# A change to a kernel

A Trainium2 kernel in Tile. Each change is traced through the code before it is run; then its result is given, and at the end why.

## The inputs

From the reference program:

~~~python
D_MODEL = 1024
BATCH = 1
SEQ = 128
DEPTH = 2
DEC_BATCH = 1
DEC_SEQ = 256
PAST_LEN = 128
GRID_W = 64
HEAD_DIM = 64
MIX_W = D_MODEL
A_W = MIX_W // 4
B_W = MIX_W // 2
C_W = MIX_W // 4
A_HEADS = A_W // HEAD_DIM
B_HEADS = B_W // HEAD_DIM
B_KV = B_HEADS // 4
B_GROUP = B_HEADS // B_KV
C_HEADS = C_W // HEAD_DIM
LORA_W = 64
LORA_A = 64
LORA_G = 128
RW_W = 3 * A_W + LORA_W + LORA_A + LORA_G
AT_W = B_W + 2 * B_KV * HEAD_DIM
DN_W = 4 * C_W + 4 * C_HEADS
PROJ_W = RW_W + AT_W + DN_W
WINDOW = 128
BLOCK = 128
CHUNK = 64
CONV_K = 5
ROPE_BASE = 10000.0
ROT_HALF = HEAD_DIM // 2
ROT_PAIRS = ROT_HALF // 2
D_FF = 2816
N_MOD = 9
EPS = 1e-6
LNX_EPS = 64e-5
ATTN_SCALE = HEAD_DIM ** -0.5
NEG_INF = -1e30
kernel_name = 'hybrid_dit_rwkv7_swa_gdn_step'
~~~

The reference program's inputs, by name, type and shape:

~~~text
x_prompt: float32 [1, 128, 1024]
x_sample: float32 [1, 256, 1024]
cache_attn_k: float32 [1, 2, 128, 2, 64]
cache_attn_v: float32 [1, 2, 128, 2, 64]
state_rwkv: float32 [1, 2, 2, 4, 64, 64]
state_delta: float32 [1, 2, 2, 4, 64, 64]
c: float32 [1, 1024]
c_ctx: float32 [1024]
norm_w: float32 [2, 3, 1024]
ada_w: float32 [2, 1024, 9216]
ada_b: float32 [2, 9216]
ffn_w_in: float32 [2, 2, 1024, 5632]
ffn_w_out: float32 [2, 2, 2816, 1024]
w_in: float32 [2, 1024, 2832]
w_out: float32 [2, 1024, 1024]
rwkv_mu: float32 [2, 1024]
rwkv_w0: float32 [2, 2, 256]
rwkv_w2: float32 [2, 2, 64, 256]
rwkv_a0: float32 [2, 2, 256]
rwkv_a2: float32 [2, 2, 64, 256]
rwkv_g2: float32 [2, 128, 256]
rwkv_kk: float32 [2, 256]
rwkv_ka: float32 [2, 256]
rwkv_rk: float32 [2, 256]
rwkv_lnx_w: float32 [2, 256]
rwkv_lnx_b: float32 [2, 256]
attn_sink: float32 [2, 8]
dn_conv: float32 [2, 5, 768]
dn_A_log: float32 [2, 2, 4]
dn_dt_bias: float32 [2, 2, 4]
dn_norm_w: float32 [2, 64]
final_norm_w: float32 [1024]
~~~

## The kernel

This version passes the check below. Parts that the changes do not touch are left out, as marked.

~~~python
from contextlib import ExitStack, contextmanager
import heapq
import numpy as np
import concourse.bass as bass
import concourse.tile as tile
from concourse import mybir
from concourse._compat import with_exitstack
F32 = mybir.dt.float32
F32R = mybir.dt.float32r
BF16 = mybir.dt.bfloat16
I32 = mybir.dt.int32
AF = mybir.ActivationFunctionType
ALU = mybir.AluOpType
AX = mybir.AxisListType
P = 128
DM = 1024
KT = 8
# ... lines 18 to 20 left out
TOK = 384
# ... lines 22 to 32 left out
ROOM = {"kA": "h", "kS": "h", "vt": "h", "pt": "h", "ev": "h", "w0b": "h", "lora": "h", "yb": "r"}
TUNE = {'near': (-1.0, -1.0), 'ahead': 8000.0, 'ahead2': 8000.0, 'finish': 5000.0, 'clock': True, 'dummy': 53.5, 'd1': 3600.0, 'd2': 7000.0}
BIAS = {"ada02": -100000.0, "ada03": -100000.0, "ada04": -100000.0, "ada05": -100000.0, "ada06": -100000.0,
    "ada11": -100000.0, "ada12": -100000.0, "ada13": -100000.0, "ada14": -100000.0, "ada15": -100000.0,
    "ada16": -100000.0, "ada17": -100000.0, "ada18": -100000.0, "attn0.1": 500.0, "attn2.0": 3000.0,
    "attn2.1": 22600.0, "gates.0": 12700.0, "inv0.0": -16400.0, "inv0.1": -22600.0, "inv1.1": -9500.0,
# ... lines 39 to 45 stand in the diff
    c = {}
    c["ident"] = np.eye(P)
    c["sel16"] = u % 32 == np.arange(16)[None, :]
    c["ones_mean"] = np.full((P, P), 1.0 / DM)
    c["blk"] = (u // 64) == (t // 64)
    c["blkm"] = c["blk"] / 64.0
# ... lines 52 to 56 left out
    c["le"] = u <= t
# ... lines 58 to 62 left out
    pos = np.arange(256)
# ... lines 64 to 75 left out
_COFF = {}
_n = 0
for _k, _v in _C.items():
    _COFF[_k] = (_n, _v.shape[1])
    _n += _v.shape[1]
_CW = _n
_CKEEP = _COFF["aplace"][0]
# ... lines 83 to 103 left out
class View:
# ... lines 105 to 110 left out
    def rearrange(self, s, **kw):
        return self._step(lambda a: a.rearrange(s, **kw))
    def to_broadcast(self, shape):
        return self._step(lambda a: a.to_broadcast(shape))
    def partition_broadcast(self, n):
        return self._step(lambda a: a.partition_broadcast(n))
    def bitcast(self, dt):
        return self._step(lambda a: a.bitcast(dt))
# ... lines 119 to 138 left out
class Op:
    __slots__ = ("eng", "meth", "args", "kw", "cost", "lat", "preds", "succs", "bufs", "idx", "cp", "need", "ready",
                 "start", "end", "tset", "label", "group", "seed", "filler", "follows", "pos", "held", "stall", "dma", "alts", "done",
                 "name", "real", "parts", "seq", "lead", "mode", "out", "port")
class _Eng:
    def __init__(self, rec, name):
        self.rec, self.name = rec, name
    def __getattr__(self, meth):
# ... lines 147 to 152 stand in the diff
    AF.Ln: "natural_log_exp_and_others",
    AF.Exp: "natural_log_exp_and_others",
# ... lines 155 to 158 left out
class Recorder:
# ... lines 160 to 162 left out
        self.layer, self.label, self.group, self.seed, self.filler, self.after, self.lead = "", "", None, False, False, (), 0.0
# ... lines 164 to 175 left out
    def tile(self, tag, shape, dtype=F32, name=None):
        b = Buf(self, tag, shape, dtype, f"{name or tag}_{len(self.bufs)}")
        self.bufs.append(b)
        return b.view()
    @contextmanager
    def chain(self):
        self.parts = []
        yield
        parts, self.parts = self.parts, None
        self.add("tensor", "chain", (), {}, parts)
    def add(self, eng, meth, args, kw, parts=None):
# ... lines 187 to 197 left out
        for _, args, kw in op.parts:
# ... lines 199 to 249 left out
    def copy(self, out, in_, pool=True):
        c = [("scalar", "copy", dict(out=out, in_=in_)), ("vector", "tensor_copy", dict(out=out, in_=in_))]
        if pool and in_.buf.tag not in PSUM:
            c.append(("gpsimd", "tensor_copy", dict(out=out, in_=in_)))
        return self.any(*c)
    def scale(self, out, in_, s):
        return self.any(
            ("scalar", "activation", dict(out=out, in_=in_, func=AF.Copy, scale=s)),
            ("vector", "tensor_scalar", dict(out=out, in0=in_, scalar1=s, scalar2=None, op0=ALU.mult)),
        )
    def negate(self, out, in_):
        return self.any(
            ("scalar", "activation", dict(out=out, in_=in_, func=AF.Copy, scale=-1.0)),
            ("vector", "tensor_scalar", dict(out=out, in0=in_, scalar1=-1.0, scalar2=None, op0=ALU.mult)),
        )
    def tt(self, out, in0, in1, op):
        kw = dict(out=out, in0=in0, in1=in1, op=op)
        return self.any(("vector", "tensor_tensor", kw), ("gpsimd", "tensor_tensor", kw))
    def stt(self, **kw):
        return self.vector.scalar_tensor_tensor(**kw)
    def fill(self, out, v):
        return self.any(*[(e, "memset", dict(ap=out, constant=v)) for e in ("gpsimd", "vector")])
    def product(self, m, a, kw):
# ... lines 273 to 281 left out
        rows, wide = up(k), up(mm)
        if dt == F32R:
            rows = wide = P
# ... lines 285 to 296 left out
    def stream(self, t, seq, tiles, speed, mode=None):
        end = t
        for c, full, cells, _, shape, load in seq:
            if shape != mode:
                if mode is not None:
                    t = max([t] + tiles) + SWITCH + load
                mode = shape
# ... lines 304 to 309 left out
    def estimate(self, op):
        _, a, kw = op.parts[0] if op.eng == "tensor" else (0, op.args, op.kw)
# ... lines 312 to 314 left out
        ps = any(v.buf.tag in PSUM for v in views)
# ... lines 316 to 370 left out
    def order(self):
# ... lines 372 to 397 left out
        pos = 0.0
# ... lines 399 to 408 left out
        for tag, t in tags.items():
# ... lines 410 to 419 left out
            t.free, t.live, t.wait = [(0.0, i) for i in range(t.n)], set(), []
# ... lines 421 to 438 left out
        free = dict.fromkeys(engs, 0.0)
# ... lines 440 to 442 left out
        def enter(op):
            if op.lead > 0 or op.pos <= work + (self.ahead2 if op.follows else self.ahead):
# ... lines 445 to 447 left out
            else:
                heapq.heappush(gated, (op.pos - (self.ahead2 if op.follows else self.ahead), op.idx))
        def turn(e, kind, t):
            x = port["gpsimd" if e == "vector" else "vector"] if kind else (0.0, 0.0)
            if kind == 1:
# ... lines 453 to 459 stand in the diff
            if op.need == 0:
                enter(op)
        while len(out) < len(ops):
            progress = False
            for t in tags.values():
                if t.wait and t.free and (stuck or min(t.free)[0] <= now):
# ... lines 466 to 472 left out
            for e in engs:
# ... lines 474 to 479 left out
                while avail[e]:
# ... lines 481 to 493 left out
                    if not ok:
                        t.wait.append((*item, e))
# ... lines 496 to 534 left out
                if e == "tensor" and self.clock and self.dummy and past:
                    while now >= (win + 1) * TICK:
                        win, warm, busy, over = win + 1, busy >= COLS, over, 0.0
                    while past and past[0][0] < now - TICK:
                        dens -= past.pop(0)[1]
                    c = self.dummy if pick is None else ops[pick[1]].cost
                    left = dens + (0.0 if pick is None else ops[pick[1]].held)
                    for x in past:
                        if x[0] > now + c - TICK:
                            break
                        left -= x[1]
                    if left < (self.d2 if pick is None else self.d1):
                        if pick is not None:
                            heapq.heappush(avail[e], pick)
# ... lines 549 to 556 stand in the diff
                        heapq.heappush(wake, free[e])
                        progress = True
# ... lines 559 to 565 left out
                for b in op.bufs:
                    if b.slot is None:
                        t = tags[b.tag]
                        x = min(t.free)
                        t.free.remove(x)
# ... lines 571 to 577 left out
                if e == "tensor":
# ... lines 579 to 582 left out
                    mode = op.out
# ... lines 584 to 613 left out
                for b in op.bufs:
                    b.left -= 1
                    b.last = max(b.last, op.end + op.lat)
                    if b.left == 0:
# ... lines 618 to 620 left out
                        heapq.heappush(wake, b.last)
# ... lines 622 to 627 left out
            if not progress:
                while wake and wake[0] <= now:
# ... lines 630 to 632 left out
                    continue
                if not wake:
# ... lines 635 to 646 stand in the diff
            ps = self.pools[1].tile([P, 512], F32, name="idle_ps")[:]
# ... lines 648 to 654 stand in the diff
                    pool = self.pools[1] if b.tag in PSUM else self.pools[2] if b.tag.startswith("dram") else self.pools[0]
                    b.real = pool.tile(b.shape, b.dtype, tag=f"{b.tag}_{b.slot}", name=b.name)[:]
# ... lines 657 to 661 left out
            for meth, args, kw in op.parts if op.eng == "tensor" else [(op.meth, op.args, op.kw)]:
                ins = getattr(getattr(self.nc, op.eng), meth)(*[fix(x) for x in args], **{k: fix(x) for k, x in kw.items()})
                op.name.append(getattr(getattr(ins, "ins", ins), "name", None))
# ... lines 665 to 669 left out
def hybrid_step(ctx: ExitStack, tc: tile.TileContext, ins, outs, dbg=None, depth=DEPTH):
    dbg = dbg or {}
    I = ins
# ... lines 673 to 679 left out
    def u2(name, dt=F32):
        return ut(name, dt)[:, 0:2 * TOK].rearrange("p (t c) -> p t c", t=2)
    def tt(name, w=TOK, dt=F32):
        return nc.tile("t", [P, w], dt, name)
    def bank(name="ps"):
        return nc.tile("ps", [P, 512], F32, name)
    def small(name, shape, dt=F32):
        return nc.tile(name, shape, dt, name)
# ... lines 688 to 695 left out
    cst = small("cst", [P, _CKEEP])
# ... lines 697 to 702 left out
    def C(name):
        o, w = _COFF[name]
        return cst[:, o:o + w]
    ident = C("ident")
# ... lines 707 to 738 left out
        ps = bank("aps")
# ... lines 740 to 780 left out
        ps = bank("aps3")
# ... lines 782 to 806 left out
        sc = nc.tile("dram_ada", [4, 2, DM], F32, "adas")
# ... lines 808 to 813 left out
        ps = bank("aps2")
# ... lines 815 to 817 left out
    def scaled(l, n, k):
        x = cur.xs[k] = nc.tile("u", [P, 2 * NC2], F32R, "xs")
        hi, lo = x[:, 0:NC2], x[:, NC2:2 * NC2]
# ... lines 821 to 838 left out
        ps = bank("rps")
# ... lines 840 to 843 left out
    def split_w(raw, nk, w=P):
        hi = nc.tile("w", [P, KT, P], F32R, "whi")
        lo = nc.tile("w", [P, KT, P], F32R, "wlo")
        nc.scalar.copy(out=hi[:, 0:nk, 0:w], in_=raw[:, 0:nk, 0:w])
# ... lines 848 to 853 left out
    def mm3(ps, wc, k, a, n, first, last, m=P):
        hi, lo = wc
        ah, al = a[:, 0:n], a[:, n:2 * n]
        nc.tensor.matmul(ps, lhsT=hi[:, k, 0:m], rhs=ah, start=first, stop=False)
        nc.tensor.matmul(ps, lhsT=hi[:, k, 0:m], rhs=al, start=False, stop=False)
        nc.tensor.matmul(ps, lhsT=lo[:, k, 0:m], rhs=ah, start=False, stop=last)
    def normed(wc, ps, m=P):
# ... lines 861 to 870 left out
    def ffn(l, f, nxt, side):
# ... lines 872 to 875 left out
        for t in range(NH):
# ... lines 877 to 884 left out
            s4 = nc.tile("s4", [P, 4], F32, "s4")
# ... lines 886 to 909 left out
    def turned(k):
        if k == 0:
            cur.yt = [[ut("yt")[:, 0:512] for _ in range(3)] for _ in range(2)]
        xw = tt("xw")
        nc.scale(xw, xT[:, k, :], V("final_w", k))
        ps = bank("yps")
        for t in range(3):
            nc.tensor.transpose(ps[:, t * P:(t + 1) * P], xw[:, t * P:(t + 1) * P], ident)
        for t in range(3):
            nc.copy(cur.yt[k // 4][t][:, (k % 4) * P:(k % 4 + 1) * P], ps[:, t * P:(t + 1) * P])
    def nxt_norm(l, n):
        def f(k):
            if l < depth:
                scaled(l, n, k)
            else:
# ... lines 925 to 930 stand in the diff
        prj = [None] * 14
        def new_prj(i):
            x = ut("prj")
            for j in range(2):
                for a, b in ((0, 2), (130, 132), (388, 390)):
                    nc.fill(x[:, j * PADW + a:j * PADW + b], 0.0)
                prj[i + j] = x[:, j * PADW:(j + 1) * PADW]
        def evac(ps, dst):
            s4 = nc.tile("s4", [P, 4], F32, "s4")
            nc.scalar.copy(out=s4[:, 0:2], in_=ps[:, TOK:NC2])
            gt = tt("pg")
            nc.vector.tensor_tensor(out=gt, in0=ps[:, 0:TOK], in1=rstd, op=ALU.mult)
            for g, (a, b) in enumerate(GRP):
# ... lines 944 to 949 left out
        two = lambda x: [x[:, a:b] for a, b in GRP]
# ... lines 951 to 996 left out
        def unit(dst, src, scale_in, post):
# ... lines 998 to 1000 left out
            nc.tensor.matmul(ps[:, 0:TOK], lhsT=C("blk"), rhs=sq, start=True, stop=True)
            rin = tt("urin")
            nc.scalar.activation(out=rin, in_=ps[:, 0:TOK], func=AF.Ln, bias=eps_t)
            nc.scalar.activation(out=rin, in_=rin, func=AF.Exp, scale=-0.5)
            nc.stt(out=dst, in0=src, scalar=post, in1=rin, op0=ALU.mult, op1=ALU.mult)
        tok = [None] * 3
        def token_major(i, src):
            x = u2("tok").rearrange("p t c -> p (t c)")
            tok[i] = [x[:, b * 256:(b + 1) * 256] for b in range(3)]
            for b in range(3):
                ps = bank("tokp")
                for t in range(2):
                    nc.tensor.transpose(ps[:, t * P:(t + 1) * P], src[:, t, b * P:(b + 1) * P], ident)
                nc.copy(tok[i][b], ps[:, 0:256])
        bonus = u2("bonus")
# ... lines 1016 to 1022 stand in the diff
        def whole(s1, m):
            x = s1[4 * m:4 * m + 24].rearrange("(m c) x -> m (c x)", c=4)[:, 0:P * P]
            return x.rearrange("m (p q) -> p m q", p=P)
        def new_l(S, kind, d, name="L"):
            S.L[d][kind] = ut(name)[:, 0:768].rearrange("p (m c) -> p m c", m=6)
        def put_l(S, kind, d, t):
            if kind not in zs:
                zs[kind] = nc.tile("dram_s1", [96, 32 * P + 32], F32, "s1")
            nc.sync.dma_start(out=whole(zs[kind], (d * 2 + t) * 6), in_=S.L[d][kind])
        def rwkv_pre(t):
            nc.label = f"preR{t}"
            S = st[t]
# ... lines 1035 to 1040 left out
            S.mid = nc.tile("mid", [P, 2, 2, 3], F32, "mid")
            S.step = nc.tile("step", [P, 2], F32, "step")
            kds = []
            for d in range(2):
# ... lines 1045 to 1067 left out
                first, last = (0, 128) if d == 0 else (128, 0)
# ... lines 1069 to 1088 left out
            nc.tensor.matmul(ps[:, 0:TOK], lhsT=C("blk"), rhs=bq, start=True, stop=True)
            nc.vector.tensor_tensor(out=bonus[:, t, :], in0=ps[:, 0:TOK], in1=sh[4 + t], op=ALU.mult)
        def delta_pre(t):
# ... lines 1092 to 1096 left out
            S.gam = nc.tile("gam", [P, 2, 3], F32, "gam")
# ... lines 1098 to 1150 left out
        def stage_inv(kind):
# ... lines 1152 to 1162 left out
            for c in range(31, 0, -1):
                w = 32 - c
                p3 = pr[:, 0:c * w].rearrange("q (a b) -> q a b", a=c)
                nc.tt(p3, R[:, 0:c, c:c + 1].to_broadcast([112, c, w]), Z[:, c:c + 1, c:32].to_broadcast([112, c, w]), ALU.mult)
                nc.tt(Z[:, 0:c, c:32], Z[:, 0:c, c:32], p3, ALU.subtract)
            nc.copy(ZT, Z.rearrange("q r t -> q t r"))
            zc[kind] = [nc.tile("b", [P, 24, 32], F32, nm) for nm in ("Zc", "ZTc")]
            for src, dst, nm in zip((Z, ZT), zc[kind], ("dram_s2", "dram_s3")):
# ... lines 1171 to 1173 left out
                nc.sync.dma_start(out=dst, in_=s2.rearrange("m q t -> q m t"))
        def stage_lev(kind):
# ... lines 1176 to 1183 stand in the diff
                    M = slice((d * 2 + t) * 6, (d * 2 + t) * 6 + 6)
                    nc.sync.dma_start(out=L, in_=whole(zs[kind], M.start))
                    Zc, ZTc = (x[:, M, :] for x in zc[kind])
                    Y = S.Y[d][kind] = ut("Y")[:, 0:768].rearrange("p (m c) -> p m c", m=6)
                    A = tt("A").rearrange("p (m c) -> p m c", m=6)
                    nc.fill(Y, 0.0)
                    nc.fill(A, 0.0)
                    for c in range(4):
                        q = slice(32 * c, 32 * c + 32)
                        a = slice(32 * (c % 2), 32 * (c % 2) + 32)
# ... lines 1194 to 1245 stand in the diff
        s0 = small("s0", [P, 2, 2, 2, 64])
        nc.sync.dma_start(out=s0, in_=I["states"][l])
        srn = small("srn", [P, 2, 2, 64])
        def zero_bank(ps):
            ps.buf.free_order = True
# ... lines 1251 to 1389 stand in the diff
            nc.copy(x[:, 0:TOK], y, pool=False)
            nc.tt(x[:, TOK:2 * TOK], y, x[:, 0:TOK], ALU.subtract)
        def blk_mean(src):
            ps = bank("bm")
            nc.tensor.matmul(ps[:, 0:TOK], lhsT=C("blkm"), rhs=src, start=True, stop=True)
            return ps[:, 0:TOK]
        def rsq(ps, eps):
            rin = tt("rsq")
            nc.scalar.activation(out=rin, in_=ps, func=AF.Ln, bias=eps)
            nc.scalar.activation(out=rin, in_=rin, func=AF.Exp, scale=-0.5)
            return rin
        def out_rwkv(t, po):
# ... lines 1402 to 1424 left out
        vt = ut("vt")[:, 0:512].rearrange("p (b c) -> p b c", b=4)
# ... lines 1426 to 1445 left out
        def attn(b):
# ... lines 1447 to 1450 left out
            for kv in range(2):
# ... lines 1452 to 1454 left out
                step = 4 if b == 0 else 2
                for g0 in range(0, 4, step):
                    mxs = nc.tile("mxs", [P, 4, step], F32, "mxs")
# ... lines 1458 to 1491 left out
            for q in range(w // P):
                pts = []
                for pe in pes:
                    ps = bank("ptp")
                    for g in range(4):
                        nc.tensor.transpose(ps[:, blkc(g)], pe[g][:, blkc(q)], ident)
                    pts.append(ut("pt")[:, 0:512])
                    nc.copy(pts[-1], ps)
                with nc.chain():
                    for kv, pt in enumerate(pts):
                        nc.tensor.matmul(pv[half(kv), :], lhsT=vt[:, 0 if b == 0 else 1 + q, half(kv)], rhs=pt, start=(q == 0), stop=(q == w // P - 1))
            p3 = pv.rearrange("p (g c) -> p g c", g=4)
            for q in range(2):
                nc.scalar.copy(out=yb[q][:, :, blkc(b)], in_=p3[:, 2 * q:2 * q + 2, :])
        def scan(t, step, out, name):
# ... lines 1507 to 1514 stand in the diff
            rwkv_pre(t)
        stage_inv(0)
        nc.label = "prD"
        cop = [u2("co") for _ in range(3)]
# ... lines 1519 to 1539 left out
        ps = bank("pab")
# ... lines 1541 to 1551 left out
        ps = bank("abp")
        for b in range(3):
            nc.tensor.matmul(ps[:, b * 16:(b + 1) * 16], lhsT=abT[:, b * P:(b + 1) * P], rhs=C("sel16"), start=True, stop=True)
        ab = small("ab", [P, 3, 16])
# ... lines 1556 to 1562 stand in the diff
        nc.vector.scalar_tensor_tensor(out=z1, in0=z0, scalar=-1.0, in1=z0, op0=ALU.mult, op1=ALU.min)
        nc.scalar.activation(out=z1, in_=z1, func=AF.Exp)
        nc.vector.tensor_scalar(out=z2, in0=z1, scalar1=1.0, scalar2=None, op0=ALU.add)
        nc.vector.scalar_tensor_tensor(out=z3, in0=z2, scalar=-1.0, in1=z1, op0=ALU.add, op1=ALU.subtract)
        nc.vector.reciprocal(out=z4, in_=z2)
        nc.vector.tensor_tensor(out=z3, in0=z3, in1=z4, op=ALU.mult)
        nc.scalar.activation(out=z2, in_=z2, func=AF.Ln)
        nc.vector.scalar_tensor_tensor(out=z0, in0=z0, scalar=0.0, in1=z2, op0=ALU.max, op1=ALU.add)
        nc.vector.tensor_tensor(out=z0, in0=z0, in1=z3, op=ALU.subtract)
        gl = small("gl", [P, 3, 8])
        nc.vector.scalar_tensor_tensor(out=gl, in0=z0, scalar=-1.0, in1=nA[:, None, :].to_broadcast([P, 3, 8]), op0=ALU.mult, op1=ALU.mult)
        ps = bank("gcum")
        for q, nm in enumerate(("le", "ge", "gt", "lt")):
            nc.tensor.matmul(ps[:, q * 12:(q + 1) * 12], lhsT=C(nm), rhs=gl[:, :, (q % 2) * 4:(q % 2) * 4 + 4], start=True, stop=True)
        cg = small("cg", [P, 24])
        nc.copy(cg.rearrange("p (d h b) -> p d h b", d=2, h=4), ps[:, 0:24].rearrange("p (d b h) -> p d h b", d=2, b=3))
        eg = small("eg", [P, 4, 3, 4])
        nc.scalar.activation(out=eg.rearrange("p q b h -> p (q b h)"), in_=ps[:, 0:48], func=AF.Exp)
        neg = small("neg", [P, 2, 3, 4])
# ... lines 1582 to 1587 stand in the diff
        nc.negate(cr, ps[0:24, 0:P])
        cdr = nc.tile("dram_c", [24, P], F32, "cdr")
# ... lines 1590 to 1594 left out
        qn, kn = cop[0], cop[1]
        token_major(1, cop[2])
        token_major(2, kn)
        nc.label = "prA"
        aq = [u2("aq"), u2("aq")]
# ... lines 1600 to 1652 left out
    ps = bank("fps")
# ... lines 1654 to 1665 left out
_OUTS = [
    (1, 128, 1024), (1, 256, 1024), (DEPTH, 128, 128), (DEPTH, 128, 128), (DEPTH, 128, 2, 2, 64), (1, 2, 2, 4, 64, 64),
]
def _build(nc, arrays, dbg=None, **kw):
# ... lines 1670 to 1672 left out
    outs = [nc.dram_tensor(f"out_{i}", s, F32, kind="ExternalOutput").ap() for i, s in enumerate(_OUTS)]
# ... lines 1674 to 1677 left out
def _arrays(inputs):
    I = {n: np.asarray(a) for n, a in inputs.items()}
    cat = np.concatenate
    A = {}
    cst = np.zeros((P, _CW), np.float32)
# ... lines 1683 to 1688 left out
    cols = [I[n].reshape(-1, P) for n in ("norm_w", "ada_b", "final_norm_w", "rwkv_mu", "rwkv_a0")]
# ... lines 1690 to 1696 left out
    tiles = lambda w: w.reshape(*w.shape[:-2], w.shape[-2] // P, P, w.shape[-1] // P, P)
# ... lines 1698 to 1709 left out
    st = np.stack([I["state_rwkv"][0].swapaxes(-1, -2), I["state_delta"][0]], 1)
# ... lines 1711 to 1727 left out
~~~

## The check

Each version is built for the chip and then run in the instruction-level simulator with its race detector on. The run must end, and the outputs must be finite and agree with the reference within bounds. A version can fail by a data race, a semaphore race, a deadlock, NaN or inf, wrong values, a read of memory that it has not written, or a refusal by the build. The simulator fills memory that was never written with NaN and refuses most reads of bytes that still belong to an earlier tile. Tile gives a tile its slot at its first write; tiles of one tag take their slots in the order in which the code first writes them, while other ready work may be reordered; a deadlock over slots is found when the kernel is built.

## Change 1, to the kernel above

~~~diff
--- before.py
+++ after.py
@@ -39,7 +39,7 @@
     "lev0.0": -900.0, "lev1.0": 800.0, "lev1.1": -21400.0, "prA.1": -3000.0, "prD.0": -20100.0, "prD.1": 4700.0,
     "preD0.0": 7000.0, "preD1.0": 500.0, "preD1.1": 26600.0, "preR0.0": 5700.0, "preR1.1": -3200.0,
     "scD0.0": -24700.0, "scD0.1": -11900.0, "scD1.1": -3000.0, "scR0.1": -600.0, "scR1.1": -11300.0}
-PLACES = {"u": 30, "r": 3, "w": 6, "a": 3, "b": 2, "h": 5, "t": 10, "ps": 7, "mxs": 2, "dram_ada": 2, "dram_s1": 2, "dram_s2": 2, "dram_s3": 2, "s4": 6, "sqr": 4}
+PLACES = {"u": 30, "r": 3, "w": 6, "a": 3, "b": 2, "h": 5, "t": 10, "ps": 7, "mxs": 2, "dram_ada": 2, "dram_s1": 2, "dram_s2": 2, "dram_s3": 2, "s4": 6, "sqr": 2}
 def _consts():
     i = np.arange(P)
     u, t = i[:, None], i[None, :]
@@ -147,6 +147,7 @@
         return lambda *a, **k: self.rec.add(self.name, meth, a, k)
 TICK, COLS = 10240 / 3, 3060.0
 SWITCH = 95.0
+IDLE = {(P, 64): (slice(0, 64), slice(64, P))}
 _OUT = ("out", "ap", "accum_out")
 PSUM = ("ps",)
 TSETS = {
@@ -453,7 +454,7 @@
                 return max(t, x[1])
             return max(t, x[0], x[1] if kind == 3 else 0.0)
         win, busy, over, warm, ndum, past, dens, colt = 0, 0.0, 0.0, False, 0, [], 0.0, [0.0] * 16
-        mode, nsw = (P, P), 0
+        mode, nsw, idle = (P, P), 0, []
         bus, tset, now, out, emit, wake, stuck = 0.0, None, 0.0, [], [], [], False
         port = {"vector": [0.0, 0.0], "gpsimd": [0.0, 0.0]}
         for op in ops:
@@ -549,8 +550,13 @@
                         c = self.dummy * (1 if warm else 2)
                         ndum += 1
                         emit.append(None)
-                        free[e] = max([now] + colt) + c + (SWITCH + 12.0 if mode != (P, P) else 0.0)
-                        colt, mode = [free[e]] * 16, (P, P)
+                        if mode in IDLE:
+                            free[e] = max([now] + colt) + c + 13.0 * (len(IDLE[mode]) - 1)
+                        else:
+                            free[e] = max([now] + colt) + c + (SWITCH + 12.0 if mode != (P, P) else 0.0)
+                            mode = (P, P)
+                        idle.append(mode)
+                        colt = [free[e]] * 16
                         busy += self.dummy * 2.4
                         dens += self.dummy * 2.4
                         past.append((now, self.dummy * 2.4))
@@ -635,12 +641,13 @@
                     raise RuntimeError("no instruction can be issued: " + str({t: (len(x.live), x.n) for t, x in tags.items()}))
                 now = heapq.heappop(wake)
             stuck = False
-        self.tags, self.ndum, self.nsw = tags, ndum, nsw
+        self.tags, self.ndum, self.nsw, self.idle = tags, ndum, nsw, idle
         self.span, self.order_ = max(free.values()), out
         return emit
     def issue(self):
         cur = None
         emit = self.order()
+        idle = list(self.idle)
         if self.ndum:
             n = int(2.4 * self.dummy) & -32
             z = self.pools[0].tile([P, n], BF16, name="idle_z")[:]
@@ -648,7 +655,8 @@
             self.nc.vector.memset(z, 0.0)
         for op in emit:
             if op is None:
-                self.nc.tensor.matmul(ps[:, 0:n], lhsT=z[:, 0:P], rhs=z, start=True, stop=True)
+                for c in IDLE.get(idle.pop(0), (slice(0, P),)):
+                    self.nc.tensor.matmul(ps[c, 0:n], lhsT=z[:, 0:c.stop - c.start], rhs=z, start=True, stop=True)
                 continue
             for b in op.bufs:
                 if b.real is None:
@@ -925,6 +933,7 @@
                 turned(k)
             square(k)
         return f
+    ORDER = {0: (0, 1, 2), 1: (0, 2, 1)}
     def mixer(l):
         make_rstd()
         rstd = cur.rstd
@@ -1016,7 +1025,7 @@
         zc, zs = {}, {}
         st = [K(), K()]
         for S in st:
-            S.L, S.Y, S.s, S.e, S.q = [[None, None], [None, None]], [[None, None], [None, None]], {}, {}, {}
+            S.L, S.Y, S.s, S.e, S.q = [[None, None], [None, None]], [[None, None], [None, None]], None, None, None
         b3 = lambda x: x.rearrange("p (b c) -> p b c", b=3)
         half = lambda hh: slice(64 * hh, 64 * hh + 64)
         blkc = lambda b: slice(b * P, (b + 1) * P)
@@ -1176,8 +1185,9 @@
             nc.label = f"lev{kind}"
             p6 = lambda x, w: x[:, 0:6 * w].rearrange("p (m c) -> p m c", m=6)
             lo, hi = slice(0, 64), slice(64, 128)
+            lohi = [(slice(64 * e, 64 * e + 32), slice(64 * e + 32, 64 * e + 64)) for e in range(2)]
             for t in range(2):
-                S, last = st[t], []
+                S, As, Ls, Zs = st[t], [], [], []
                 for d in range(2):
                     new_l(S, kind, d, "L2")
                     L = S.L[d][kind]
@@ -1194,52 +1204,57 @@
                         nc.copy(Y[q, :, q], (Zc, ZTc)[d][q])
                         if (c < 2) == (d == 0):
                             nc.copy(A[q, :, a], (ZTc, Zc)[d][q])
-                    ps = bank("q1")
-                    Q = tt("Q1", 192).rearrange("p (m c) -> p m c", m=6)
-                    lohi = [(slice(64 * e, 64 * e + 32), slice(64 * e + 32, 64 * e + 64)) for e in range(2)]
-                    with nc.chain():
+                    As.append(A)
+                    Ls.append(L)
+                    Zs.append((Zc, ZTc))
+                Ys = [S.Y[d][kind] for d in range(2)]
+                ps = bank("q1")
+                Q = tt("Q1")
+                with nc.chain():
+                    for d in range(2):
                         for m in range(6):
                             for l2, h2 in lohi:
-                                nc.tensor.matmul(ps[h2, m * 32:m * 32 + 32], lhsT=L[l2, m, h2], rhs=ZTc[l2, m, :], start=True, stop=True)
-                    for l2, h2 in lohi:
-                        nc.negate(Q[h2], p6(ps, 32)[h2])
-                    pz, pt = bank("z1"), bank("z2")
-                    with nc.chain():
+                                nc.tensor.matmul(ps[h2, (6 * d + m) * 32:(6 * d + m) * 32 + 32], lhsT=Ls[d][l2, m, h2], rhs=Zs[d][1][l2, m, :], start=True, stop=True)
+                for l2, h2 in lohi:
+                    nc.negate(Q[h2, :], ps[h2, 0:TOK])
+                Q = Q.rearrange("p (m c) -> p m c", m=12)
+                pz, pt = bank("z1"), bank("z2")
+                with nc.chain():
+                    for d in range(2):
                         for m in range(6):
-                            cs = slice(m * 32, m * 32 + 32)
+                            cs = slice((6 * d + m) * 32, (6 * d + m) * 32 + 32)
                             for l2, h2 in lohi:
-                                nc.tensor.matmul(pz[l2, cs], lhsT=Q[h2, m, :], rhs=Zc[h2, m, :], start=True, stop=True)
+                                nc.tensor.matmul(pz[l2, cs], lhsT=Q[h2, 6 * d + m, :], rhs=Zs[d][0][h2, m, :], start=True, stop=True)
                             for l2, h2 in lohi:
-                                nc.tensor.matmul(pt[h2, cs], lhsT=Zc[h2, m, :], rhs=Q[h2, m, :], start=True, stop=True)
+                                nc.tensor.matmul(pt[h2, cs], lhsT=Zs[d][0][h2, m, :], rhs=Q[h2, 6 * d + m, :], start=True, stop=True)
+                for d in range(2):
                     for e, (l2, h2) in enumerate(lohi):
-                        z3, t3 = p6(pz, 32)[l2], p6(pt, 32)[h2]
+                        z3, t3 = (p6(x[:, 192 * d:192 * d + 192], 32) for x in (pz, pt))
                         if d == 0:
-                            nc.copy(Y[l2, :, h2], z3)
+                            nc.copy(Ys[d][l2, :, h2], z3[l2])
                             if e == 0:
-                                nc.copy(A[h2, :, 0:32], t3)
+                                nc.copy(As[d][h2, :, 0:32], t3[h2])
                         else:
-                            nc.copy(Y[h2, :, l2], t3)
+                            nc.copy(Ys[d][h2, :, l2], t3[h2])
                             if e == 1:
-                                nc.copy(A[l2, :, 32:64], z3)
-                    ps = bank("q2")
-                    Q = tt("Q2").rearrange("p (m c) -> p m c", m=6)
-                    for m in range(6):
-                        x = A[lo, m, :] if d == 0 else Y[lo, m, lo]
-                        nc.tensor.matmul(ps[hi, m * 64:m * 64 + 64], lhsT=L[lo, m, hi], rhs=x, start=True, stop=True)
-                    nc.negate(Q[hi], p6(ps, 64)[hi])
-                    last.append((Q, A, Y))
+                                nc.copy(As[d][l2, :, 32:64], z3[l2])
+                ps = [bank("q2") for _ in range(2)]
+                Q = [tt("Q2").rearrange("p (m c) -> p m c", m=6) for _ in range(2)]
+                with nc.chain():
+                    for d in range(2):
+                        for m in range(6):
+                            x = As[d][lo, m, :] if d == 0 else Ys[d][lo, m, lo]
+                            nc.tensor.matmul(ps[d][hi, m * 64:m * 64 + 64], lhsT=Ls[d][lo, m, hi], rhs=x, start=True, stop=True)
+                for d in range(2):
+                    nc.negate(Q[d][hi], p6(ps[d], 64)[hi])
                 pz = [bank("z3") for _ in range(2)]
                 with nc.chain():
                     for m in range(6):
-                        for d, (Q, A, Y) in enumerate(last):
-                            x, y = (Q[hi, m, :], Y[hi, m, hi]) if d == 0 else (A[hi, m, :], Q[hi, m, :])
+                        for d in range(2):
+                            x, y = (Q[d][hi, m, :], Ys[d][hi, m, hi]) if d == 0 else (As[d][hi, m, :], Q[d][hi, m, :])
                             nc.tensor.matmul(pz[d][(lo, hi)[d], m * 64:m * 64 + 64], lhsT=x, rhs=y, start=True, stop=True)
-                for d, (Q, A, Y) in enumerate(last):
-                    if d == 0:
-                        nc.copy(Y[lo, :, hi], p6(pz[d], 64)[lo])
-                    else:
-                        nc.copy(Y[hi, :, lo], p6(pz[d], 64)[hi])
-        ORDER = {0: (0, 1, 2), 1: (0, 2, 1)}
+                nc.copy(Ys[0][lo, :, hi], p6(pz[0], 64)[lo])
+                nc.copy(Ys[1][hi, :, lo], p6(pz[1], 64)[hi])
         twice = lambda x: x[:, None, :].to_broadcast([P, 2, 64])
         heads = lambda x: x.rearrange("p (a c) -> p a c", a=2)
         nc.label = ""
@@ -1251,139 +1266,168 @@
             with nc.chain():
                 for b in range(3):
                     nc.tensor.matmul(ps[:, blkc(b)], lhsT=zerob, rhs=amask[:, 0, 0, :], start=(b == 0), stop=False)
-        def rwkv_step(t, d, pos, po):
+        def rwkv_step(t, pos, po):
             nc.label = f"scR{t}"
             S = st[t]
-            b = ORDER[d][pos]
-            last = pos == 2 and d == 1
+            bs = [ORDER[d][pos] for d in range(2)]
+            dirs = list(enumerate(bs))
+            at = lambda d, hh: slice(d * P + 64 * hh, d * P + 64 * hh + 64)
             if pos == 1:
-                S.s[d] = nc.tile("sc0", [P, 64], F32, "sc0")
-                nc.scale(S.s[d], s0[:, 0, d, t, :], S.mid[:, d, 0, b:b + 1])
-                S.q[d] = nc.tile("sqr", [P, P], F32, "sq0")
-                nc.stt(out=heads(S.q[d]), in0=twice(s0[:, 0, d, t, :]), scalar=S.mid[:, d, 0, b:b + 1], in1=heads(C("blk")), op0=ALU.mult, op1=ALU.mult)
-            SQ = S.q.get(d)
-            G2 = u2("G")
-            nc.fill(G2, 0.0)
-            mo = _COFF[("le", "ge")[d]][0]
-            pg = [bank("gram") for _ in range(2)]
-            with nc.chain():
+                S.s = nc.tile("sc0", [P, 2, 64], F32, "sc0")
+                S.q = nc.tile("sqr", [P, 2, P], F32, "sq0")
+                for d, b in dirs:
+                    nc.scale(S.s[:, d, :], s0[:, 0, d, t, :], S.mid[:, d, 0, b:b + 1])
+                    nc.stt(out=heads(S.q[:, d, :]), in0=twice(s0[:, 0, d, t, :]), scalar=S.mid[:, d, 0, b:b + 1], in1=heads(C("blk")), op0=ALU.mult, op1=ALU.mult)
+            SQ = S.q
+            G = []
+            for d, b in dirs:
+                G2 = u2("G")
+                nc.fill(G2, 0.0)
+                mo = _COFF[("le", "ge")[d]][0]
+                pg = [bank("gram") for _ in range(2)]
+                with nc.chain():
+                    for hh in range(2):
+                        o = half(hh)
+                        nc.tensor.matmul(pg[hh][:, 0:P], lhsT=S.bt[o, d, b, :], rhs=S.kr[d][o, b, 1, :], start=True, stop=True)
+                    for hh in range(2):
+                        o = half(hh)
+                        nc.tensor.matmul(pg[hh][:, P:3 * P], lhsT=S.kt[o, d, b, :], rhs=S.kr[d][o, b].rearrange("p a c -> p (a c)"), start=True, stop=True)
                 for hh in range(2):
-                    o = half(hh)
-                    nc.tensor.matmul(pg[hh][:, 0:P], lhsT=S.bt[o, d, b, :], rhs=S.kr[d][o, b, 1, :], start=True, stop=True)
-                for hh in range(2):
-                    o = half(hh)
-                    nc.tensor.matmul(pg[hh][:, P:3 * P], lhsT=S.kt[o, d, b, :], rhs=S.kr[d][o, b].rearrange("p a c -> p (a c)"), start=True, stop=True)
-            for hh in range(2):
-                nc.vector.copy_predicated(out=G2[:, hh, :], mask=cst[:, mo:mo + TOK].bitcast(I32), data=pg[hh][:, 0:TOK])
-            ps = bank("btk")
-            nc.tensor.transpose(ps[:, 0:P], S.bt[:, d, b, :], ident)
-            nc.tensor.transpose(ps[:, P:2 * P], S.kt[:, d, b, :], ident)
-            bk = tt("bk", 2 * P).rearrange("p (a c) -> p a c", a=2)
-            nc.copy(bk.rearrange("p a c -> p (a c)"), ps[:, 0:2 * P])
-            vh = [tok[0][b][:, t * P + 64 * hh:t * P + 64 * hh + 64] for hh in range(2)]
-            vp = tt("vp", P)
+                    nc.vector.copy_predicated(out=G2[:, hh, :], mask=cst[:, mo:mo + TOK].bitcast(I32), data=pg[hh][:, 0:TOK])
+                G.append(G2)
+            if pos < 2:
+                ps = bank("btk")
+                with nc.chain():
+                    for d, b in dirs:
+                        nc.tensor.transpose(ps[:, blkc(2 * d)], S.bt[:, d, b, :], ident)
+                        nc.tensor.transpose(ps[:, blkc(2 * d + 1)], S.kt[:, d, b, :], ident)
+                bk = []
+                for d in range(2):
+                    bk.append(tt("bk", 2 * P).rearrange("p (a c) -> p a c", a=2))
+                    nc.copy(bk[d].rearrange("p a c -> p (a c)"), ps[:, 2 * d * P:2 * d * P + 2 * P])
+            vh = [[tok[0][b][:, t * P + 64 * hh:t * P + 64 * hh + 64] for hh in range(2)] for b in bs]
             ps = bank("w1")
             with nc.chain():
-                for hh in range(2):
-                    for c in range(2):
-                        nc.tensor.matmul(ps[half(c), half(hh)], lhsT=G2[:, hh, P + 64 * c:P + 64 * c + 64], rhs=vh[hh], start=(hh == 0 or pos == 0), stop=(pos == 0))
+                for d in range(2):
+                    for hh in range(2):
+                        for c in range(2):
+                            nc.tensor.matmul(
+                                ps[half(c), at(d, hh)], lhsT=G[d][:, hh, P + 64 * c:P + 64 * c + 64], rhs=vh[d][hh],
+                                start=(d == hh == 0 or pos == 0), stop=(pos == 0),
+                            )
             if pos:
                 with nc.chain():
-                    for c in range(2):
-                        nc.tensor.matmul(ps[half(c), 0:P], lhsT=S.kr[d][:, b, 0, half(c)], rhs=SQ, start=False, stop=True)
-            nc.copy(vp, ps[:, 0:P])
+                    for d, b in dirs:
+                        for c in range(2):
+                            nc.tensor.matmul(ps[half(c), blkc(d)], lhsT=S.kr[d][:, b, 0, half(c)], rhs=SQ[:, d, :], start=False, stop=(d == 1))
+            vp = tt("vp", 2 * P)
+            nc.copy(vp, ps[:, 0:2 * P])
             ps = bank("w2")
             with nc.chain():
-                for hh in range(2):
-                    for c in range(2):
-                        nc.tensor.matmul(ps[half(c), half(hh)], lhsT=S.Y[d][0][:, 3 * hh + b, half(c)], rhs=vp[:, half(hh)], start=True, stop=True)
-            W = tt("W", P)
-            nc.copy(W, ps[:, 0:P])
+                for d, b in dirs:
+                    for hh in range(2):
+                        for c in range(2):
+                            nc.tensor.matmul(ps[half(c), at(d, hh)], lhsT=S.Y[d][0][:, 3 * hh + b, half(c)], rhs=vp[:, at(d, hh)], start=True, stop=True)
+            W = tt("W", 2 * P)
+            nc.copy(W, ps[:, 0:2 * P])
             if pos < 2:
                 ps = bank("sn")
                 with nc.chain():
+                    for d in range(2):
+                        for hh in range(2):
+                            o = half(hh)
+                            nc.tensor.matmul(ps[o, half(d)], lhsT=bk[d][:, 1, o], rhs=vh[d][hh], start=(d == 0), stop=False)
+                with nc.chain():
+                    for d in range(2):
+                        for hh in range(2):
+                            o = half(hh)
+                            nc.tensor.matmul(ps[o, half(d)], lhsT=bk[d][:, 0, o], rhs=W[:, at(d, hh)], start=False, stop=(d == 1))
+                if pos == 0:
+                    for d, b in dirs:
+                        nc.vector.tensor_scalar(out=srn[:, d, t, :], in0=ps[:, half(d)], scalar1=S.mid[:, d, 1, b:b + 1], scalar2=None, op0=ALU.mult)
+                else:
+                    S1 = nc.tile("sc1", [P, 2, 64], F32, "sc1")
+                    nc.vector.tensor_tensor(out=S1, in0=heads(ps[:, 0:P]), in1=S.s, op=ALU.add)
+                    S.q = nc.tile("sqr", [P, 2, P], F32, "sq1")
+                    for d in range(2):
+                        nc.stt(out=heads(S.q[:, d, :]), in0=twice(S1[:, d, :]), scalar=S.step[:, d:d + 1], in1=heads(C("blk")), op0=ALU.mult, op1=ALU.mult)
+            with nc.chain():
+                for d, b in dirs:
                     for hh in range(2):
-                        o = half(hh)
-                        nc.tensor.matmul(ps[o, 0:64], lhsT=bk[:, 1, o], rhs=vh[hh], start=True, stop=False)
-                with nc.chain():
-                    for hh in range(2):
-                        o = half(hh)
-                        nc.tensor.matmul(ps[o, 0:64], lhsT=bk[:, 0, o], rhs=W[:, o], start=False, stop=True)
-                if pos == 0:
-                    nc.vector.tensor_scalar(out=srn[:, d, t, :], in0=ps[:, 0:64], scalar1=S.mid[:, d, 1, b:b + 1], scalar2=None, op0=ALU.mult)
-                else:
-                    S1 = nc.tile("sc1", [P, 64], F32, "sc1")
-                    nc.vector.tensor_tensor(out=S1, in0=ps[:, 0:64], in1=S.s[d], op=ALU.add)
-                    S.q[d] = nc.tile("sqr", [P, P], F32, "sq1")
-                    nc.stt(out=heads(S.q[d]), in0=twice(S1), scalar=S.step[:, d:d + 1], in1=heads(C("blk")), op0=ALU.mult, op1=ALU.mult)
-            with nc.chain():
-                for hh in range(2):
-                    nc.tensor.matmul(po[half(hh), blkc(b)], lhsT=vh[hh], rhs=G2[:, hh, 2 * P:3 * P], start=False, stop=False)
+                        nc.tensor.matmul(po[half(hh), blkc(b)], lhsT=vh[d][hh], rhs=G[d][:, hh, 2 * P:3 * P], start=False, stop=False)
             if pos:
                 with nc.chain():
+                    for d, b in dirs:
+                        for hh in range(2):
+                            nc.tensor.matmul(po[half(hh), blkc(b)], lhsT=SQ[:, d, half(hh)], rhs=S.kr[d][:, b, 1, :], start=False, stop=False)
+            with nc.chain():
+                for d, b in dirs:
                     for hh in range(2):
-                        nc.tensor.matmul(po[half(hh), blkc(b)], lhsT=SQ[:, half(hh)], rhs=S.kr[d][:, b, 1, :], start=False, stop=False)
-            with nc.chain():
-                for hh in range(2):
-                    o = half(hh)
-                    nc.tensor.matmul(po[o, blkc(b)], lhsT=W[:, o], rhs=G2[:, hh, 0:P], start=False, stop=last)
-        def delta_step(t, d, pos, po):
+                        nc.tensor.matmul(po[half(hh), blkc(b)], lhsT=W[:, at(d, hh)], rhs=G[d][:, hh, 0:P], start=False, stop=(pos == 2 and d == 1))
+        def delta_step(t, pos, po):
             nc.label = f"scD{t}"
             S = st[t]
-            b = ORDER[d][pos]
-            last = pos == 2 and d == 1
+            bs = [ORDER[d][pos] for d in range(2)]
+            dirs = list(enumerate(bs))
+            at = lambda d, hh: slice(d * P + 64 * hh, d * P + 64 * hh + 64)
+            four = lambda x: x.rearrange("p (x c) -> p x c", x=4)
             if pos == 1:
-                S.e[d] = s0[:, 1, d, t, :]
-            S0 = S.e.get(d)
+                S.e = s0[:, 1, :, t, :]
+            vt = [tok[1][b][:, t * P:(t + 1) * P] for b in bs]
             if pos:
-                SQ = nc.tile("sqr", [P, P], F32, "eq")
-                nc.tt(heads(SQ), twice(S0), heads(C("blk")), ALU.mult)
-            vt = tok[1][b][:, t * P:(t + 1) * P]
-            if pos:
-                vp = tt("dvp", P)
+                SQ = nc.tile("sqr", [P, 2, P], F32, "eq")
+                nc.tt(
+                    SQ.rearrange("p d (a c) -> p d a c", a=2), S.e[:, :, None, :].to_broadcast([P, 2, 2, 64]),
+                    heads(C("blk"))[:, None, :, :].to_broadcast([P, 2, 2, 64]), ALU.mult,
+                )
                 ps = bank("ks")
                 with nc.chain():
-                    for c in range(2):
-                        nc.tensor.matmul(ps[half(c), 0:P], lhsT=kn[:, t, b * P + 64 * c:b * P + 64 * c + 64], rhs=SQ, start=True, stop=True)
-                for hh in range(2):
-                    o = half(hh)
-                    h = 2 * t + hh
-                    nc.vector.scalar_tensor_tensor(out=vp[:, o], in0=ps[:, o], scalar=neg[:, d, b, h:h + 1], in1=vt[:, o], op0=ALU.mult, op1=ALU.add)
-            else:
-                vp = vt
+                    for d, b in dirs:
+                        for c in range(2):
+                            nc.tensor.matmul(ps[half(c), blkc(d)], lhsT=kn[:, t, b * P + 64 * c:b * P + 64 * c + 64], rhs=SQ[:, d, :], start=True, stop=True)
+                vp = tt("dvp", 2 * P)
+                for d, b in dirs:
+                    for hh in range(2):
+                        h = 2 * t + hh
+                        nc.vector.scalar_tensor_tensor(
+                            out=vp[:, at(d, hh)], in0=ps[:, at(d, hh)], scalar=neg[:, d, b, h:h + 1], in1=vt[d][:, half(hh)], op0=ALU.mult, op1=ALU.add
+                        )
+                vt = [vp[:, blkc(d)] for d in range(2)]
             ps = bank("yu")
             with nc.chain():
-                for hh in range(2):
-                    for c in range(2):
-                        nc.tensor.matmul(ps[half(c), half(hh)], lhsT=S.Y[d][1][:, 3 * hh + b, half(c)], rhs=vp[:, half(hh)], start=True, stop=True)
-            U = tt("U", 2 * P).rearrange("p (a c) -> p a c", a=2)
-            for hh in range(2):
-                o = half(hh)
-                h = 2 * t + hh
-                nc.scale(U[:, 0, o], ps[:, o], beta[:, b, d * 4 + h:d * 4 + h + 1])
-                if pos < 2:
-                    nc.scale(U[:, 1, o], ps[:, o], ber[:, d, b, h:h + 1])
+                for d, b in dirs:
+                    for hh in range(2):
+                        for c in range(2):
+                            nc.tensor.matmul(ps[half(c), at(d, hh)], lhsT=S.Y[d][1][:, 3 * hh + b, half(c)], rhs=vt[d][:, half(hh)], start=True, stop=True)
+            U = []
+            for x in (bp, rp)[0:2 if pos < 2 else 1]:
+                U.append(tt("U", 2 * P))
+                nc.vector.tensor_tensor(out=four(U[-1]), in0=four(ps[:, 0:2 * P]), in1=x[:, pos, t, :, None].to_broadcast([P, 4, 64]), op=ALU.mult)
             if pos < 2:
                 ps = bank("sd")
                 with nc.chain():
-                    for hh in range(2):
-                        nc.tensor.matmul(ps[half(hh), 0:64], lhsT=tok[2][b][:, t * P + 64 * hh:t * P + 64 * hh + 64], rhs=U[:, 1, half(hh)], start=True, stop=True)
-                sn = nc.tile("sd", [P, 64], F32, "sd")
+                    for d, b in dirs:
+                        for hh in range(2):
+                            nc.tensor.matmul(ps[half(hh), half(d)], lhsT=tok[2][b][:, t * P + 64 * hh:t * P + 64 * hh + 64], rhs=U[1][:, at(d, hh)], start=True, stop=True)
+                sn = nc.tile("sd", [P, 2, 64], F32, "sd")
                 if pos == 0:
-                    nc.copy(sn, ps[:, 0:64])
-                    nc.sync.dma_start(out=outs[5][0, l, d, 2 * t:2 * t + 2].rearrange("h k v -> (h k) v"), in_=sn)
+                    nc.copy(sn.rearrange("p d c -> p (d c)"), ps[:, 0:P])
+                    for d in range(2):
+                        nc.sync.dma_start(out=outs[5][0, l, d, 2 * t:2 * t + 2].rearrange("h k v -> (h k) v"), in_=sn[:, d, :])
                 else:
-                    nc.vector.scalar_tensor_tensor(out=sn, in0=S0, scalar=S.gam[:, d, b:b + 1], in1=ps[:, 0:64], op0=ALU.mult, op1=ALU.add)
+                    for d, b in dirs:
+                        nc.vector.scalar_tensor_tensor(out=sn[:, d, :], in0=S.e[:, d, :], scalar=S.gam[:, d, b:b + 1], in1=ps[:, half(d)], op0=ALU.mult, op1=ALU.add)
             if pos:
                 with nc.chain():
+                    for d, b in dirs:
+                        for hh in range(2):
+                            nc.tensor.matmul(po[half(hh), blkc(b)], lhsT=SQ[:, d, half(hh)], rhs=S.qd[:, d, blkc(b)], start=False, stop=False)
+            with nc.chain():
+                for d, b in dirs:
                     for hh in range(2):
-                        nc.tensor.matmul(po[half(hh), blkc(b)], lhsT=SQ[:, half(hh)], rhs=S.qd[:, d, blkc(b)], start=False, stop=False)
-            with nc.chain():
-                for hh in range(2):
-                    o = half(hh)
-                    nc.tensor.matmul(po[o, blkc(b)], lhsT=U[:, 0, o], rhs=S.D[d][hh][:, b, :], start=False, stop=last)
+                        nc.tensor.matmul(po[half(hh), blkc(b)], lhsT=U[0][:, at(d, hh)], rhs=S.D[d][hh][:, b, :], start=False, stop=(pos == 2 and d == 1))
             if pos == 1:
-                S.e[d] = sn
+                S.e = sn
         ys = {}
         def split_y(k, y):
             x = ys[k] = nc.tile("u", [P, 2 * TOK], F32R, "y")
@@ -1507,8 +1551,7 @@
             po = bank(name)
             zero_bank(po)
             for pos in range(3):
-                for d in range(2):
-                    step(t, d, pos, po)
+                step(t, pos, po)
             out(t, po)
         token_major(0, shp[2])
         for t in range(2):
@@ -1556,7 +1599,8 @@
         nc.vector.tensor_copy(out=ab.rearrange("p b c -> p (b c)"), in_=ps[:, 0:48])
         beta = small("beta", [P, 3, 8])
         nc.scalar.activation(out=beta, in_=ab[:, :, 8:16], func=AF.Sigmoid)
-        z0, z1, z2, z3, z4 = (small(f"z{q}", [P, 3, 8]) for q in range(5))
+        zt = tt("zt", 120).rearrange("p (q b h) -> p q b h", q=5, b=3)
+        z0, z1, z2, z3, z4 = (zt[:, q] for q in range(5))
         nA = small("nA", [P, 8])
         nc.scalar.activation(out=nA, in_=dnb[:, 1, :], func=AF.Exp)
         nc.vector.tensor_tensor(out=z0, in0=ab[:, :, 0:8], in1=dnb[:, 0, None, :].to_broadcast([P, 3, 8]), op=ALU.add)
@@ -1582,6 +1626,12 @@
         nc.vector.tensor_scalar(out=neg, in0=eg[:, 0:2], scalar1=-1.0, scalar2=None, op0=ALU.mult)
         ber = small("ber", [P, 2, 3, 4])
         nc.vector.tensor_tensor(out=ber, in0=eg[:, 2:4], in1=beta.rearrange("p b (d h) -> p d b h", d=2), op=ALU.mult)
+        bp, rp = (small(f"scan{q}", [P, 3, 2, 4]) for q in range(2))
+        pair = lambda x: x.rearrange("p (t h) -> p t h", t=2)
+        for x, of in ((bp, lambda d, b: beta[:, b, 4 * d:4 * d + 4]), (rp, lambda d, b: ber[:, d, b, :])):
+            for d in range(2):
+                for pos in range(3):
+                    nc.copy(x[:, pos, :, 2 * d:2 * d + 2], pair(of(d, ORDER[d][pos])), pool=False)
         ps = bank("ctp")
         nc.tensor.transpose(ps[0:24, 0:P], cg, ident)
         cr = tt("cr", P)[0:24]
~~~

### Trace

1. Hunks in order.
- `PLACES`: tag `sqr` goes from 4 slots to 2.
- `IDLE`, `idle`, `issue`: dummy matmuls into `idle_ps` become two 64-partition halves in mode (128, 64).
- `ORDER` moves out of `mixer`; `S.s`, `S.e`, `S.q` start as None.
- `stage_lev`: both directions share banks q1, z1, z2; `Q` grows to [128, 384]; tags `u`, `t`, `ps`.
- `rwkv_step`, `delta_step`: both directions in one call; `sqr` tiles become [128, 2, 128]; banks btk, w1, w2, sn, ks, yu, sd hold both.
- `scan` drops the `d` loop.
- `z0..z4` become views of one `t` tile `zt`.
- New `scan0`, `scan1` (`bp`, `rp`), [128, 3, 2, 4].

2. Idle matmuls. n = int(128.4) & -32 = 128. Halves write `ps[0:64, 0:128]` and `ps[64:128, 0:128]` with `lhsT=z[:, 0:64]`: two column tiles, same rows. `idle.append(mode)` sits in the same block as `emit.append(None)`, so `idle.pop(0)` has one entry per None. Nobody reads `idle_ps`.

3. `sqr` with 2 slots. Can one scan hold more than two? In `rwkv_step` at pos 1, sq0 is written, `SQ = S.q` keeps it, and sq1 is written while sq0 still has readers (`lhsT=SQ[:, d, half(hh)]`): two live. sq1 is last read at pos 2. `delta_step` holds one per pos. A single scan fits. Two scans interleaved could each take one slot, but the slot-grant code in `order()` is left out. Size is 2 × 1024 bytes against 4 × 512 before. A deadlock stays possible, not shown.

4. `stage_lev`, bank q1. `lohi` is [(0:32, 32:64), (64:96, 96:128)]. Columns: d=0, m=0 gives 0:32; d=1, m=0 gives 192:224; d=1, m=5 gives 352:384. The two matmuls per m use rows 0:32 into partitions 32:64 and rows 64:96 into partitions 96:128. The Trainium skill, "PSUM — Partial Sum Buffer", states that unordered writes from different row tiles of one tiling mode raise a collision in one bank × quadrant; here each quadrant is written by one row tile only, for both d. `nc.negate(Q[h2, :], ps[h2, 0:TOK])` reads exactly the written 384 columns of those partitions.

5. Banks z1, z2. `pz[l2, cs]` comes from rows h2 and `pt[h2, cs]` from rows h2, again one row tile per quadrant. `Q[h2, 6 * d + m, :]` lies in the negated partitions. The copies take `x[:, 192 * d:192 * d + 192]` through `p6`, then `z3[l2]`, `t3[h2]`, the written partitions. Every matmul has `start=True, stop=True`, and a start clears bits, not data. Stages q2 and z3 keep one bank per direction with 6 × 64 = 384 columns and the same operands as before.

6. Slot pressure in `stage_lev`. Both L and both Y are live together (four `u` of 30), with `As` two, Q1 one and Q2 two of ten `t`. At most two banks are needed per chain out of 7.

7. Bank btk: four transposes fill 0:128 up to 384:512; `bk[d]` copies columns 256d to 256d+256. `bk` is defined and used only under `pos < 2`.

8. Bank w1 at pos 1 and 2. `start=(d == hh == 0 or pos == 0)` is true for d=0, hh=0, c=0 and c=1. These clear the bits of the bank on partitions 0:64 and 64:128. The same page says later groups without the start flag overwrite where bits are clear, provided columns are disjoint. Columns are 0:64, 64:128, 128:192, 192:256. Each is overwritten once, then the second chain adds onto `blkc(d)`, 0:128 and 128:256, where bits are set. The second chain shares `ps` with the first and follows it. At pos 0 all eight matmuls start and stop, and `vp` reads 0:256, all written.

9. Bank sn. `start=(d == 0)`: hh=0 clears partitions 0:64, hh=1 clears 64:128, both writing columns 0:64. d=1 overwrites 64:128. The second chain adds `bk[d][:, 0, o]` against `W[:, at(d, hh)]` on each. `heads(ps[:, 0:P])` is [128, 2, 64] indexed by d, matching `S.s`. The add has one PSUM input, on VectorE.

10. `po` accumulation. `ORDER` gives blocks (0,0) at pos 0, (1,2) at pos 1, (2,1) at pos 2. `zero_bank` writes 0:384 with start at b=0, so all later matmuls add. At pos 0 both directions add into `blkc(0)` on the same row tile. `stop` falls on the last chain at pos 2, d=1, for both hh. How `free_order` treats this is in lines left out. At pos 0, `SQ = S.q` is None and unused, since `st` is rebuilt per layer.

11. `delta_step` state. `S.e = s0[:, 1, :, t, :]` is [128, 2, 64] over d, as the old index `s0[:, 1, d, t, :]` shows. The broadcast `S.e[:, :, None, :]` times `heads(C("blk"))[:, None, :, :]` gives [128, 2, 2, 64], three free dims, all SBUF, so legal on either engine of `nc.tt`. At pos 1 `sn[:, d, :]` is written for both d before `S.e = sn`; pos 2 reads it. The one-slot tag `sd` is written at pos 0 and pos 1 of each scan; pos 0 is freed by its two DMAs. In the `vp` loop `vt[d]` is still the token tile, rebound only afterwards.

12. Do `bp` and `rp` line up with the bank yu? `four(ps[:, 0:256])` has x = 2d + hh, since `at(d, hh)` starts at 128d + 64hh. The writer is `x[:, pos, :, 2 * d:2 * d + 2] = pair(of(d, ORDER[d][pos]))`, and `pair` splits h into (t, hh) with h = 2t + hh. So `bp[:, pos, t, 2d + hh]` = `beta[:, b, 4d + 2t + hh]`. Example: pos 1, t=1, d=1, hh=0 gives b=2, column 6, equal to the old `d * 4 + h`. Six copies cover each tile fully. `rp` takes `ber[:, d, b, h]` alike. `U[0]` is the beta product and `U[1]` the `ber` product; at pos 2 only `U[0]` exists and only it is read. `bp` and `rp` are bound in `mixer`; the scan calls are not printed, but they need `neg` from the same stretch and the label and `ps` lines between.

13. Bank sd and output. `ps[half(hh), half(d)]` fills columns 0:128 on all partitions; `nc.copy` reads 0:128; each DMA sends `sn[:, d, :]`, 256 contiguous bytes per partition, to `outs[5][0, l, d, ...]`.

14. `zt`: 5 × 3 × 8 = 120 columns. z0 is written by the add, z1 from z0, z2 from z1, z3 from z2 and z1, z4 from z2, each before its read. The slices are disjoint, and dependencies per tile only get stricter.

15. Space. `sc0` and `sc1` grow by 256 bytes each, `scan0/1` add 96 bytes each, five 96-byte `z` tags go. The total cannot be formed from the printed lines.

16. Weighing. No fault follows from the printed lines. The possible ones are a slot deadlock on `sqr`, `sd` or `ps` in the unseen grant code, then a refusal for space. The riskiest new access is the shared accumulation in w1 and sn, closed by `start=(d == hh == 0 or pos == 0)` and `start=(d == 0)`, which start once per partition half before any partial sum exists. The version is expected to pass.

Verdict before the run: it passes the check (chance of passing: 80 in 100).

### Result

The version passed the check.

## Why change 1 passed

A near version failed with a data race:

~~~text
PsumBankConflict: PSUM bank conflict (core 0): PE WRITE(idle_ps_66) and the earlier PE WRITE(idle_ps_66) both use PSUM bank 0, partitions 0-31, and nothing orders them: the earlier instruction is PE instruction #2575 and engine PE is only synchronized with PE instructions through #2420. PSUM collision: two Tensor Engine matmuls from different row tiles (stationary operands at SBUF partitions 0 and 64, tiling mode 64x128) write the same PSUM bank quadrant (partitions 0-127 and 0-127) without ordering. The PE array runs different row tiles of one tiling mode concurrently; on trn2 this is NRT error 1004 (PSUM_COLLISION) at 4 or more fp32 columns per matmul and silently wrong sums at 1-2 columns [cut]
~~~

From that version to this one:

~~~diff
--- before.py
+++ after.py
@@ -148,10 +148,5 @@
 TICK, COLS = 10240 / 3, 3060.0
 SWITCH = 95.0
-_HALF = (slice(0, 64), slice(64, P))
-IDLE = {
-    (P, 64): [(slice(0, P), c, 0) for c in _HALF],
-    (64, P): [(r, slice(0, P), q) for q, r in enumerate(_HALF)],
-    (64, 64): [(r, c, q) for q, r in enumerate(_HALF) for c in _HALF],
-}
+IDLE = {(P, 64): (slice(0, 64), slice(64, P))}
 _OUT = ("out", "ap", "accum_out")
 PSUM = ("ps",)
@@ -661,6 +656,6 @@
         for op in emit:
             if op is None:
-                for rows, cols, q in IDLE.get(idle.pop(0), ((slice(0, P), slice(0, P), 0),)):
-                    self.nc.tensor.matmul(ps[cols, q * n:q * n + n], lhsT=z[rows, 0:cols.stop - cols.start], rhs=z[rows], start=True, stop=True)
+                for c in IDLE.get(idle.pop(0), (slice(0, P),)):
+                    self.nc.tensor.matmul(ps[c, 0:n], lhsT=z[:, 0:c.stop - c.start], rhs=z, start=True, stop=True)
                 continue
             for b in op.bufs:
@@ -1325,5 +1320,5 @@
                     for d, b in dirs:
                         for c in range(2):
-                            nc.tensor.matmul(ps[half(c), blkc(d)], lhsT=S.kr[d][:, b, 0, half(c)], rhs=SQ[:, d, :], start=False, stop=True)
+                            nc.tensor.matmul(ps[half(c), blkc(d)], lhsT=S.kr[d][:, b, 0, half(c)], rhs=SQ[:, d, :], start=False, stop=(d == 1))
             vp = tt("vp", 2 * P)
             nc.copy(vp, ps[:, 0:2 * P])
@@ -1347,5 +1342,5 @@
                         for hh in range(2):
                             o = half(hh)
-                            nc.tensor.matmul(ps[o, half(d)], lhsT=bk[d][:, 0, o], rhs=W[:, at(d, hh)], start=False, stop=True)
+                            nc.tensor.matmul(ps[o, half(d)], lhsT=bk[d][:, 0, o], rhs=W[:, at(d, hh)], start=False, stop=(d == 1))
                 if pos == 0:
                     for d, b in dirs:
~~~

The most exposed place is the dummy matmul, where every write goes into the single bank of `idle_ps`. The rule comes from the Trainium skill, "PSUM — Partial Sum Buffer", and the message reports its second half: column tiles may share a bank on disjoint partitions, but different row tiles of one tiling mode may not write one bank × quadrant unordered.

This version keeps only `IDLE = {(P, 64): (slice(0, 64), slice(64, P))}` and issues `lhsT=z[:, 0:c.stop - c.start], rhs=z`. Both matmuls take all 128 rows from partition 0 and write partitions 0:64 and 64:128, columns 0:128. Any other mode takes the `else` branch, sets `mode = (P, P)` and issues one full matmul.

The near version also had the entry `(64, P): [(r, slice(0, P), q) ...]` with `lhsT=z[rows, ...]` and `ps[cols, q * n:q * n + n]`. With n = 128, rows 0:64 wrote columns 0:128 and rows 64:128 wrote columns 128:256, both on partitions 0-127 of one bank. This matches the message: stationary operands at partitions 0 and 64, mode 64x128, instruction #2575 unordered with the later write. Disjoint columns did not separate them.

The `(64, 64)` entry has the same shape of hazard; no message names it. A chip run of this version: not run.

The trace in hindsight. Step 2 decided the conflict that the message reports: "two column tiles, same rows", with the row-tile rule cited in step 4. Its closing remark that nobody reads `idle_ps` protects nothing, since the near version's collision was between two writes. Step 16 named w1 and sn as riskiest; the near version failed at the dummy matmuls.

Steps 3, 6, 8, 10, 11, 12 and 14 rested in part on left-out lines: slot grants, the tag behind `ut`, chain order, `free_order`, the slot count of `sd`, the place of the scan calls, dependency tracking. The result settles, for the build and the simulator, the doubts on a deadlock over `sqr`, `sd` or `ps` and on space.

To carry over. When a matmul is split into tiles that write one PSUM bank, filler matmuls that nobody reads included, check the start partition of each `lhsT` and the tiling mode: different row tiles of one tiling mode must not write the same bank × quadrant unordered, even at disjoint columns.
